# A change to a kernel

A Trainium2 kernel in raw Bass. Each change is traced through the code before it is run; then its result is given, and at the end why.

## The inputs

From the reference program:

~~~python
D_MODEL = 1024
BATCH = 1
SEQ = 256
DEPTH = 4
N_MIXERS = 3
N_CONV_LAYERS = (DEPTH + 2) // 3
N_POOL_LAYERS = (DEPTH + 1) // 3
N_ATTN_LAYERS = DEPTH // 3
CONV_WIDTH = 3
POOL_WINDOWS = (2, 4, 8, 16)
N_POOL_GROUPS = len(POOL_WINDOWS)
POOL_GROUP_CH = D_MODEL // N_POOL_GROUPS
HEAD_DIM = 128
N_HEADS = D_MODEL // (2 * HEAD_DIM)
Q_BLOCK = 128
NUM_BUCKETS = 32
MAX_DISTANCE = 128
D_FF = ((8 * D_MODEL // 3 + 255) // 256) * 256
EPS = 1e-6
DEPTH_2 = 2
D_MIX = D_MODEL
ATT_HEAD_DIM = 64
ATT_WIDTH = D_MIX // 2
ATT_HEADS = ATT_WIDTH // ATT_HEAD_DIM
DILATED_GROUPS = ((128, 1), (512, 4), (2048, 16))
ROPE_THETA = 500000.0
ROPE_DIM = ATT_HEAD_DIM // 4
MLSTM_WIDTH = D_MIX - ATT_WIDTH
MLSTM_HEADS = 4
MLSTM_HEAD_DIM = MLSTM_WIDTH // MLSTM_HEADS
MLSTM_CHUNK = 64
CONV_WIDTH_2 = 5
N_GATES = 4
IN_WIDTH = 3 * ATT_WIDTH + 4 * MLSTM_WIDTH + N_GATES * MLSTM_HEADS
D_FF_2 = ((8 * D_MODEL // 3 + 127) // 128) * 128
N_NORMS = 6
NORM_EPS = 1e-6
NEG_BIG = -1e30
def setup_inputs(seed=0):
    out = dict(first_inputs(seed))
    for name, value in second_inputs(seed + 1).items():
        if name != "x":
            out[name + "_2"] = value
    return out
def setup_inputs(seed=0):
    import zlib
    import numpy as np
    out = dict(_drawn_inputs(seed))
    spreads = {}
    factors = {'conv_b_2': 8.0}
    for name, (base, spread) in spreads.items():
        noise = np.random.default_rng([zlib.crc32(name.encode()), seed]).standard_normal(out[name].shape)
        drawn = base * np.exp(spread * noise) if base else spread * noise
        out[name] = __import__('jax').numpy.asarray(drawn.astype(out[name].dtype))
    for name, factor in factors.items():
        out[name] = (out[name] * factor).astype(out[name].dtype)
    return out
~~~

## The kernel

This version passes the check below. Parts that the changes do not touch are left out, as marked.

~~~python
from contextlib import ExitStack
import numpy as np
import concourse.bass as bass
from concourse import mybir
F32 = mybir.dt.float32
F32R = mybir.dt.float32r
ALU = mybir.AluOpType
ACT = mybir.ActivationFunctionType
AX = mybir.AxisListType
P = 128
S = 256
H = S // P
D = 1024
KC = D // P
FF = 2816
W = 256
# ... lines 17 to 75 left out
    at, cols, parts = {}, 0, []
    for name, a in t.items():
        a = np.asarray(a, np.float32).reshape(P, -1)
        at[name] = (cols, a.shape[1])
# ... lines 80 to 92 left out
def plan_stages():
    kinds = ["conv", "ffn", "pool", "ffn", "attn", "ffn", "conv", "ffn",
             "ffn", "mix", "ffn", "ffn", "mix", "ffn"]
    stages, u0 = [], 0
    for n, kind in enumerate(kinds):
        st = {"kind": kind, "n": n, "u0": u0, "half": n >= 8 and kind == "ffn"}
# ... lines 99 to 119 left out
    loads, slots, before, last = [], [], [], [None] * (HI_RING + 1)
    for st in stages:
# ... lines 122 to 133 left out
class Seen:
    def __init__(self):
        self.n = {}
    def next(self, sem, k=1):
        self.n[sem.name] = self.n.get(sem.name, 0) + k
        return self.n[sem.name]
    def skip(self, sem, k):
        self.n[sem.name] = self.n.get(sem.name, 0) + k
    def now(self, sem):
        return self.n.get(sem.name, 0)
def build(nc, a, tab_at, tables, out, only=None):
    stages, total_units = plan_stages()
    hi_slot, hi_before, loaded_at = plan_units(stages)
    if only:
        stages = stages[:only]
# ... lines 149 to 153 left out
    def chunks(ap):
        return ap.rearrange("(c p) n -> p c n", p=P)
# ... lines 156 to 166 left out
    with ctx:
        def sb(name, shape, dt=F32, scope=ctx):
            return scope.enter_context(nc.sbuf_tensor(name, shape, dt))
        def sem(name):
            return ctx.enter_context(nc.semaphore(name))
# ... lines 172 to 176 left out
        Y = sb("Y", [P, H, D])
# ... lines 178 to 211 left out
        with ExitStack() as g:
            pool_y = sb("pool_y", [P, H, D], scope=g)
            sb("below_windows", [P, D], scope=g)
            windows = sb("windows", [P, H, 4, S], scope=g)
            pool_scale = sb("pool_scale", [P, D], scope=g)
        with ExitStack() as g:
            qT = sb("qT", [P, KC, S], scope=g)
            kT = sb("kT", [P, KC, S], scope=g)
            v_tok = sb("v_tok", [P, H, D], scope=g)
# ... lines 221 to 223 left out
            subln = sb("subln", [P, W], scope=g)
# ... lines 225 to 234 left out
        with ExitStack() as g:
            mqk = sb("mqk", [P, 8, S], scope=g)
            v_ext = sb("v_ext", [P, H, 4, 130], scope=g)
            out_gate = sb("out_gate", [P, H, 512], scope=g)
            with ExitStack() as early:
# ... lines 240 to 247 stand in the diff
            rope_c = sb("rope_c", [P, 2, S], scope=g)
            rope_s = sb("rope_s", [P, 2, S], scope=g)
# ... lines 250 to 260 stand in the diff
            gates = sb("gates", [P, H, 2, 2, 4], scope=g)
            f_abs = sb("f_abs", [P, H, 2, 4], scope=g)
            f_exp = sb("f_exp", [P, H, 2, 4], scope=g)
            f_ln = sb("f_ln", [P, H, 2, 4], scope=g)
            logf = sb("logf", [P, H, 2, 4], scope=g)
            cum = sb("cum", [P, H, 2, 4], scope=g)
            src = sb("src", [P, H, 2, 4], scope=g)
            decay = sb("decay", [P, 2, 4, S + P], scope=g)
# ... lines 269 to 274 stand in the diff
            cell_sum = sb("cell_sum", [P, 8], scope=g)
            cell_mean = sb("cell_mean", [P, 8], scope=g)
            cell_rstd = sb("cell_rstd", [P, 8], scope=g)
            a_prob = [sb(f"a_prob{i}", [P, H, S], scope=g) for i in range(3)]
            run_src = a_prob[0][0:4, :, :]
# ... lines 280 to 291 stand in the diff
        def pair(b):
            return psum[:, b, :].rearrange("p (c n) -> p c n", c=2)
        def acc(h):
            return psum[:, 2 * h:2 * h + 2, :].rearrange("p b n -> p (b n)")
# ... lines 296 to 312 left out
        in_read = sem("in_read")
# ... lines 314 to 325 left out
        pool_step = sem("pool_step")
        start_done = sem("start_done")
        bias_copied = sem("bias_copied")
# ... lines 329 to 334 stand in the diff
        lg_done = sem("lg_done")
        mx_ready = sem("mx_ready")
        ex_ready = sem("ex_ready")
# ... lines 338 to 346 left out
        wg_ready = sem("wg_ready")
# ... lines 348 to 356 left out
        rope_done = sem("rope_done")
# ... lines 358 to 370 left out
        def _(sp):
            def load(u, source):
                if u >= LO_RING:
                    sp.wait_ge(unit_used, u - LO_RING + 1)
                dst = raw[u % LO_RING][:].rearrange("p (c n) -> p c n", c=source.shape[1])
                sp.dma_start(dst, source).then_inc(raw_loaded[u % LO_RING], 16)
# ... lines 377 to 452 left out
            for h in range(H):
                sp.wait_ge(x_ready, 2 * H * (len(stages) - 1) + 2 * (h + 1))
# ... lines 455 to 457 left out
        def _(pe):
# ... lines 459 to 474 left out
            def arriving_rows(u, dst, h, ks, first, last):
                hi, lo = [w.rearrange("p (k n) -> p k n", k=len(ks))
                          for w in (w_hi[hi_slot[u]][:], w_lo[u % LO_RING][:])]
                rows = slice(h * P, (h + 1) * P)
# ... lines 479 to 492 left out
            def token_half(u, b, h, within=None):
                hi, lo = unit_there(u, KC)
                rows = slice(h * P, (h + 1) * P)
# ... lines 496 to 508 left out
            def pair_part(u, b, h, within=None):
                hi, lo = unit_there(u + b, KC // 2)
                rows = slice(h * P, (h + 1) * P)
# ... lines 512 to 540 left out
            def out_half(u, x_hi, x_lo, h, first, last, between=None):
                hi, lo = unit_there(u, 2)
                rows = slice(h * P, (h + 1) * P)
# ... lines 544 to 585 left out
            def ffn(u):
                def part(i, b, h, rows_come=False, low_last=False):
                    v = block_units(u, i)[b]
                    dst = bank(4 + 2 * (i % 2) + h)
                    rows = slice(h * P, (h + 1) * P)
# ... lines 591 to 666 left out
            def pool(u):
# ... lines 668 to 692 left out
                for h in range(H):
                    rows = slice(h * P, (h + 1) * P)
# ... lines 695 to 707 left out
            def attn(u):
                b_in, b_at = seen.now(in_read), seen.now(at_ready)
                def logits(hd):
                    if hd:
                        pe.wait_ge(mx_ready, seen.next(mx_ready, 2))
                    pe.wait_ge(in_read, b_in + ATTN_UNITS.index(("k", hd)) + 1)
# ... lines 714 to 744 left out
                for n in range(3, 12):
                    pe.wait_ge(in_read, b_in + n - 1)
# ... lines 747 to 778 left out
            def mix(u):
                b_in, b_rope, b_at, b_head, b_num, b_mx = (seen.now(s) for s in (
                    in_read, rope_done, at_ready, head_ready, num_read, mx_ready))
                def gate_rows(h, part):
                    G = pair(7)[0:16, :, :]
                    rows = slice(h * P, (h + 1) * P)
                    for k in range(part * KC // 2, (part + 1) * KC // 2):
                        pe.matmul(G[:, :, rows], wg_hi[:, k, :], xT[:, k, :, rows], start=k == 0, stop=False,
                                  skip_group_check=True)
# ... lines 788 to 797 left out
                pe.wait_ge(wg_ready, seen.next(wg_ready))
# ... lines 799 to 825 left out
                def rotate(n):
                    pe.wait_ge(in_read, b_in + n + 3)
                    if n >= 2:
                        pe.wait_ge(rope_done, b_rope + n - 1)
                    pe.matmul(bank((3, 7)[n % 2]), rot[:], rope[n % 2].rearrange("p c n -> p (c n)"),
                              start=True, stop=True).then_inc(rope_rot, 1)
                def key_query(hd):
                    if hd % 2 == 0:
                        pe.wait_ge(conv_out, seen.next(conv_out, 2))
                    for s in range(2):
                        mm = pe.matmul(pair(6)[:, s, :], mqk[:, 4 + hd, s * P:(s + 1) * P],
                                       mqk[:, hd, :], start=True, stop=True)
                    mm.then_inc(kq_done, 1)
                def sums(n):
# ... lines 840 to 843 left out
                    if n == 4:
                        pe.wait_ge(in_read, b_in + 12)
                    full, part = (0, 1) if d == 0 else (1, 0)
                    for h in range(H):
                        dst = bank(3 if n < 7 else 7)[:, h * 130:h * 130 + 130]
                        two = h == (1 if d == 0 else 0)
                        mm = pe.matmul(dst, wmat[n % 2][:, h * P:(h + 1) * P], v_ext[:, full, hd, :],
                                       start=True, stop=not two)
                        if two:
                            mm = pe.matmul(dst, wmat[n % 2][:, S:S + P], v_ext[:, part, hd, :],
                                           start=False, stop=True)
                    mm.then_inc(num_done, 1)
# ... lines 856 to 867 stand in the diff
                    if hd:
                        pe.wait_ge(at_ready, b_at + hd)
                    if hd == 7:
                        pe.wait_ge(in_read, b_in + 13)
                    for k in range(2):
                        for h in range(H):
                            mm = pe.transpose(pair(1 if hd < 7 else 4)[:, k, h * P:(h + 1) * P],
                                              a_prob[hd % 3][:, h, k * P:(k + 1) * P], ident[:])
                    mm.then_inc(at_done, 1)
                def head_out(hd):
                    pe.wait_ge(at_ready, b_at + hd + 1)
                    if hd in (2, 4):
                        pe.wait_ge(head_ready, b_head + hd // 2)
                    if hd == 4:
# ... lines 882 to 891 stand in the diff
                        if h == 0:
                            pe.wait_ge(in_read, b_in + max(n - 1, 2))
                        return feature_half(u + n, 4 + n % 2, h)
                    if n % 2 == 0:
                        pe.wait_ge(in_read, b_in + (9 + h if n == 10 else 11 + h))
# ... lines 897 to 957 left out
            pe.transpose(bank(7)[:, P:P + 16], rows_b[:], ident[0:16, 0:16]).then_inc(start_done, 1)
            for st in stages:
                {"ffn": ffn, "conv": conv, "pool": pool, "attn": attn, "mix": mix}[st["kind"]](st["u0"])
                if st["n"] == 0:
                    pe.wait_ge(bias_loaded, seen.next(bias_loaded, 16 * 2))
                    pe.matmul(bank(7)[0:4, :], relb[:], hot[:], start=True, stop=True).then_inc(start_done, 1)
        @block.scalar
        def _(act):
# ... lines 966 to 968 left out
            def copy(dst, source, **kw):
                return act.activation(dst, source, ACT.Copy, **kw)
            def split(u):
# ... lines 972 to 974 left out
                copy(w_hi[hi_slot[u]][:], raw[u % LO_RING][:]).then_inc(hi_ready, 1)
# ... lines 976 to 981 left out
            def load_gain(dst, st, which, loaded):
                g = norm_gain(st, which).rearrange("(a n) -> a n", a=1)
                act.dma_start(dst[:], g.broadcast_to([P, D])).then_inc(loaded, 16)
# ... lines 985 to 990 left out
            def transposed(h):
                for b in range(2):
                    act.wait_ge(xnT_done, seen.next(xnT_done))
                    copy(xT_hi[:, 4 * b:4 * b + 4, h * P:(h + 1) * P],
                         bank(2 * h + b).rearrange("p (k n) -> p k n", k=4)).then_inc(xt_hi, 1)
            def ffn(st):
# ... lines 997 to 999 left out
                for i in range(FFN_STEPS):
# ... lines 1001 to 1016 left out
                    copy(h_hi[h_slot(i)][:], h_turned[:]).then_inc(hh_ready, 1)
                    advance(min(second + 7, end + 2))
                seen.skip(prod_ready, 2 * FFN_STEPS)
            def conv(st):
                u = st["u0"]
                seen.skip(pads_ready, 1)
                for i in range(D // W):
# ... lines 1024 to 1026 left out
                    copy(gate[:], psum[:, 4:6, 0:W] if i == 0 else pair(4)).then_inc(gate_ready, 1)
                    advance(u + CONV_WITHIN[i])
                    if i == 0:
                        act.wait_ge(prodT_done, seen.next(prodT_done))
                        copy(u_pad[:, :, 1:1 + S], pair(4)).then_inc(u_ready, 1)
                    act.wait_ge(full_ready, seen.next(full_ready))
                    copy(h_hi[i % H_BUFFERS][:], h_full[:]).then_inc(hh_ready, 1)
                seen.skip(prod_ready, 1)
            def pool(st):
                advance(st["u0"] + 3)
                for g in range(4):
                    act.wait_ge(xnT_done, seen.next(xnT_done))
                    copy(xT_hi[:, 2 * g:2 * g + 2, :], pair(4 + g)).then_inc(xt_hi, 1)
                if st is not stages[-1]:
                    load_gain(gain_pre, stages[st["n"] + 1], 0, gain_pre_loaded)
            def attn(st):
# ... lines 1043 to 1050 left out
                def turned(hd):
                    act.wait_ge(at_done, seen.next(at_done))
                    copy(aT[hd % 2][:], pair(0 if hd < 3 else 6)).then_inc(at_ready, 1)
# ... lines 1054 to 1061 left out
                def high_part(hd):
                    act.wait_ge(xnT_done, seen.next(xnT_done))
                    copy(xT_hi[:, 2 * hd:2 * hd + 2, :], pair(4 + hd % 2)).then_inc(xt_hi, 1)
# ... lines 1065 to 1067 left out
                for n in range(12):
# ... lines 1069 to 1081 left out
                    e.then_inc(in_read, 1)
# ... lines 1083 to 1102 left out
            def mix(st):
# ... lines 1104 to 1106 left out
                b_in, b_conv = seen.now(in_read), seen.now(conv_sum)
# ... lines 1108 to 1114 left out
                def decays(n):
# ... lines 1116 to 1119 left out
                    for cols, s in ((slice(0, S), full), (slice(S, S + P), part)):
# ... lines 1121 to 1129 left out
                def heads_result(j):
                    act.wait_ge(pv_done, seen.next(pv_done, 2))
                    copy(out_hi[:, j, :], psum[:, 2, 0:S]).then_inc(xt_hi, 1)
                def pair_result(n, h):
                    part, c = MIX_UNITS[n]
# ... lines 1135 to 1141 stand in the diff
                def turned(hd):
                    act.wait_ge(at_done, seen.next(at_done))
                    copy(a_probT[hd % 2][:], pair(1 if hd < 7 else 4)).then_inc(at_ready, 1)
                advance(u + 3)
                for n in range(14):
# ... lines 1147 to 1153 left out
                    b = pair(4 + n % 2)
# ... lines 1155 to 1159 left out
                    elif part in ("aq", "ak"):
                        if n >= 4:
                            act.wait_ge(rope_done, seen.next(rope_done))
                        e = copy(rope[(n - 2) % 2], b)
# ... lines 1164 to 1170 left out
                    if 2 <= n < 10:
                        e.then_inc(in_read, 1)
                    if n == 1:
                        act.wait_ge(g_done, seen.next(g_done))
                        copy(gate_parts, pair(7)[0:16, :, :]).then_inc(gate_copied, 1)
                    if n in MIX_CONV_UNITS:
                        act.wait_ge(in_read, b_in + n + 1)
# ... lines 1178 to 1203 left out
                act.wait_ge(in_read, seen.next(in_read, 14))
# ... lines 1205 to 1207 left out
                copy(out_hi[:, 3, :], psum[:, 5, 0:S]).then_inc(xt_hi, 1)
                advance(u + 18)
                for b in range(2):
                    act.wait_ge(xnT_done, seen.next(xnT_done))
                    copy(xT_hi[:, 4 + 2 * b:6 + 2 * b, :], pair(6 + b)).then_inc(xt_hi, 1)
# ... lines 1213 to 1275 left out
        def _(dve):
            seen = Seen()
            cursor = [0]
            def link(ins):
                ins.then_inc(dve_step, 1)
                dve.wait_ge(dve_step, seen.next(dve_step))
            def f32(ap):
                return ap.bitcast(F32)
            def split(u):
                dve.wait_ge(hi_ready, u + 1)
                dve.tensor_tensor(w_lo[u % LO_RING][:], raw[u % LO_RING][:], f32(w_hi[hi_slot[u]][:]),
                                  ALU.subtract).then_inc(lo_ready, 1)
# ... lines 1288 to 1293 left out
            def scaled_rows(h):
                if h == 0:
                    dve.wait_ge(gain_pre_loaded, seen.next(gain_pre_loaded, 16))
                for b in range(2):
                    c = slice(b * 512, (b + 1) * 512)
                    dve.tensor_tensor(Y[:, h, c], X[:, h, c], gain_pre[:, c], ALU.mult).then_inc(xn_ready, 1)
# ... lines 1300 to 1307 left out
            def transposed(h):
                for b in range(2):
                    dve.wait_ge(xt_hi, seen.next(xt_hi))
                    cols = slice(h * P, (h + 1) * P)
                    dve.tensor_tensor(xT_lo[:, 4 * b:4 * b + 4, cols],
                                      bank(2 * h + b).rearrange("p (k n) -> p k n", k=4),
                                      f32(xT_hi[:, 4 * b:4 * b + 4, cols]), ALU.subtract).then_inc(xt_ready, 1)
            def low_of_h(i, source):
                dve.wait_ge(hh_ready, seen.next(hh_ready))
                i = h_slot(i)
                dve.tensor_tensor(h_lo[i][:], source, f32(h_hi[i][:]), ALU.subtract).then_inc(h_ready, 1)
            def turn_product(products):
                dve.wait_ge(prod_ready, products)
                rows = prod.rearrange("p h (c n) -> p h c n", c=2)
                cols = h_turned[:].rearrange("p c (h n) -> p h c n", h=H)
                for i in range(4):
                    for j in range(4):
                        ins = dve.transpose(cols[32 * j:32 * j + 32, :, :, 32 * i:32 * i + 32],
                                            rows[32 * i:32 * i + 32, :, :, 32 * j:32 * j + 32])
                ins.then_inc(hT_ready, 1)
# ... lines 1328 to 1347 left out
            def depthwise(dst, other, source, taps, width, k0, t0=0):
                for t in range(t0, width):
                    to = dst if (width - 1 - t) % 2 == 0 else other
                    frm = other if to is dst else dst
                    for c in range(2):
                        tap = taps(t, k0 + c)
                        x = source[:, c, t:t + S]
                        if t == 0:
                            ins = dve.tensor_scalar(to[:, c, :], x, tap, None, ALU.mult)
                        else:
                            ins = dve.scalar_tensor_tensor(out=to[:, c, :], in0=x, scalar=tap, in1=frm[:, c, :],
# ... lines 1359 to 1362 left out
            def conv(st):
# ... lines 1364 to 1368 left out
                for i in range(D // W):
# ... lines 1370 to 1373 left out
                    if i == 0:
                        dve.tensor_tensor(prod[:], gate[:], psum[:, 4:6, W:2 * W], ALU.mult).then_inc(prod_ready, 1)
                        advance(u + CONV_WITHIN[i])
                    else:
                        dve.tensor_tensor(u_pad[:, :, 1:1 + S], gate[:], pair(5), ALU.mult).then_inc(u_ready, 1)
# ... lines 1379 to 1382 left out
                    dve.tensor_tensor(h_full[:], conv_a[:], pair(6 + i % 2), ALU.mult).then_inc(full_ready, 1)
                    low_of_h(i, h_full[:])
            def pool(st):
                advance(st["u0"] + 3)
                dve.wait_ge(mixer_loaded, seen.next(mixer_loaded, 16 * 2))
                for g in range(4):
                    dve.wait_ge(xt_hi, seen.next(xt_hi))
                    c = slice(2 * g, 2 * g + 2)
                    dve.tensor_tensor(xT_lo[:, c, :], pair(4 + g), f32(xT_hi[:, c, :]),
                                      ALU.subtract).then_inc(xt_ready, 1)
            def attn(st):
# ... lines 1394 to 1397 left out
                dve.tensor_tensor_reduce(lam_prod2[:], lam_in[:, 2, :], lam_in[:, 3, :], 1.0, 0.0,
                                         ALU.mult, ALU.add, lam[:, 1:2]).then_inc(lam_dot, 1)
# ... lines 1400 to 1403 left out
                def logits(p):
# ... lines 1405 to 1408 left out
                    for h in range(H):
                        ins = dve.tensor_tensor_reduce(b[:, h, :], pair(6 + p % 2)[:, h, :], bias[:, p // 2, h, :],
                                                       -1.0, 3e38, ALU.add, ALU.min, neg_max[:, p % 4, h:h + 1])
                    ins.then_inc(mx_ready, 1)
                def weights(hd):
# ... lines 1414 to 1417 left out
                    for h in range(H):
                        ins = dve.tensor_scalar(probs[e][:, h, :], probs[e][:, h, :], coef[:, hd % 2, 1, h:h + 1],
                                                None, ALU.mult)
                    link(ins)
                    for h in range(H):
                        ins = dve.scalar_tensor_tensor(out=probs[p][:, h, :], in0=probs[p][:, h, :],
                                                       scalar=coef[:, hd % 2, 0, h:h + 1], in1=probs[e][:, h, :],
                                                       op0=ALU.mult, op1=ALU.add)
                    ins.then_inc(a_ready, 1)
                def output(hd):
                    dve.wait_ge(ors_ready, seen.next(ors_ready))
                    for h in range(H):
                        ins = dve.scalar_tensor_tensor(out=Y[:, h, hd * W:(hd + 1) * W],
# ... lines 1431 to 1433 left out
                    ins.then_inc(o_ready, 1)
                def low_part(hd):
                    dve.wait_ge(xt_hi, seen.next(xt_hi))
                    c = slice(2 * hd, 2 * hd + 2)
                    dve.tensor_tensor(xT_lo[:, c, :], pair(4 + hd % 2), f32(xT_hi[:, c, :]),
                                      ALU.subtract).then_inc(xt_ready, 1)
# ... lines 1440 to 1458 left out
                output(3)
                advance(u + 17)
                low_part(3)
# ... lines 1462 to 1469 stand in the diff
                b_in, b_rope, b_g, b_step = (seen.now(s) for s in (in_read, rope_done, g_act, g_step))
                scale_k = float(P) ** -0.5
                def taps(t, k):
                    return small[:, c0 + t * KC + k:c0 + t * KC + k + 1]
                def logs():
                    dve.wait_ge(g_done, seen.next(g_done, 2))
                    for h in range(H):
                        ins = dve.tensor_tensor(gates[:, h].rearrange("p d k n -> p (d k n)"),
                                                bank(0)[:, 16 * h:16 * h + 16], gbias[:], ALU.add)
                    link(ins)
# ... lines 1480 to 1483 left out
                    dve.tensor_scalar(f_exp[:], f_exp[:], 1.0, None, ALU.add).then_inc(g_in, 1)
                    link(dve.tensor_scalar(f_abs[:], f_pre, 0.0, None, ALU.min))
                    dve.wait_ge(g_act, seen.next(g_act))
                    dve.tensor_tensor(logf[:], f_abs[:], f_ln[:], ALU.subtract).then_inc(g_step, 1)
                def sources():
                    dve.wait_ge(g_done, seen.next(g_done))
                    link(dve.tensor_copy(cum[:], bank(6)[:, 0:16].rearrange("p (h d n) -> p h d n", h=H, d=2)))
                    dve.tensor_tensor(src[:], gates[:, :, :, 0, :], cum[:], ALU.subtract).then_inc(g_step, 1)
                def running_maxima():
                    dve.wait_ge(g_done, seen.next(g_done))
                    link(dve.tensor_copy(run_src.rearrange("p d n -> p (d n)"), bank(2)[0:4, :]))
# ... lines 1495 to 1499 left out
                def stabilisers():
                    dve.wait_ge(g_done, seen.next(g_done))
                    dve.tensor_tensor(m_col[:], cum[:], bank(6)[:, 16:32].rearrange("p (h d n) -> p h d n", h=H, d=2),
                                      ALU.add).then_inc(g_in, 1)
                def mask_exponents(d):
# ... lines 1505 to 1508 left out
                    dve.tensor_tensor(decay[:, d, :, S:S + P], other, mask, ALU.add)
                    dve.tensor_tensor(own, own, mask, ALU.add).then_inc(late_added, 1)
# ... lines 1511 to 1517 left out
                def rotary_position(n):
                    dve.wait_ge(rope_rot, seen.next(rope_rot))
                    if n:
                        dve.wait_ge(rope_done, b_rope + n)
                    first = 0 if n % 2 == 0 else 2
                    k = 2 * (n // 2) + 4 * (n % 2)
                    for c in range(2):
                        dve.tensor_tensor(rope_s[:, c, :], bank((3, 7)[n % 2])[:, c * S:(c + 1) * S],
                                          rotary[:, first + 1, :], ALU.mult)
# ... lines 1527 to 1533 stand in the diff
                    if d == 0:
                        dve.wait_ge(kq_done, seen.next(kq_done))
                    b = pair(6)
                    full, part = (0, 1) if d == 0 else (1, 0)
                    other = slice(P, S) if d == 0 else slice(0, P)
                    dve.scalar_tensor_tensor(out=wmat[n % 2][:, 0:S], in0=b[:, full, :], scalar=scale_k,
                                             in1=decay[:, d, hd, 0:S], op0=ALU.mult, op1=ALU.mult)
                    dve.scalar_tensor_tensor(out=wmat[n % 2][:, S:S + P], in0=b[:, part, other], scalar=scale_k,
                                             in1=decay[:, d, hd, S:S + P], op0=ALU.mult,
                                             op1=ALU.mult).then_inc(w_ready, 1)
                def head_cell(n):
# ... lines 1545 to 1548 left out
                    O = bank(3 if n < 7 else 7)[:, 0:260].rearrange("p (h n) -> p h n", h=H)
                    link(dve.tensor_tensor(den_max[:, d, :].unsqueeze(2), O[:, :, P:P + 1],
                                           floor[:, :, d, hd:hd + 1], ALU.max))
                    link(dve.scalar_tensor_tensor(out=den[:, d, :].unsqueeze(2), in0=O[:, :, P:P + 1], scalar=-1.0,
                                                  in1=den_max[:, d, :].unsqueeze(2), op0=ALU.mult, op1=ALU.max))
                    link(dve.reciprocal(den_inv[:, d, :], den[:, d, :]))
                    for h in range(H):
                        dst = cell[:, h, hd * P:(hd + 1) * P]
                        if d == 0:
                            ins = dve.tensor_scalar(dst, O[:, h, 0:P], den_inv[:, d, h:h + 1], None, ALU.mult)
                        else:
                            ins = dve.scalar_tensor_tensor(out=dst, in0=O[:, h, 0:P], scalar=den_inv[:, d, h:h + 1],
                                                           in1=dst, op0=ALU.mult, op1=ALU.add)
                    ins.then_inc(num_read, 1)
                    dve.wait_ge(num_read, seen.next(num_read))
                def attn_logits(hd):
                    dve.wait_ge(lg_done, seen.next(lg_done))
                    if hd >= 3:
                        dve.wait_ge(at_done, seen.next(at_done))
                    if hd == 1:
                        dve.wait_ge(run_stored, seen.next(run_stored, 16))
                    b = a_prob[hd % 3]
                    for h in range(H):
                        ins = dve.tensor_tensor_reduce(b[:, h, :], pair(0)[:, h, :], none[:, h, :], -1.0, 3e38,
                                                       ALU.add, ALU.min, a_max[:, hd % 3, h:h + 1])
                    ins.then_inc(mx_ready, 1)
                def attn_weights(hd):
                    dve.wait_ge(ex_ready, seen.next(ex_ready))
                    b = a_prob[hd % 3]
                    for h in range(H):
                        ins = dve.tensor_tensor_reduce(b[:, h, :], b[:, h, :], count[:, h, :], 1.0, 0.0,
                                                       ALU.mult, ALU.add, a_sum[:, hd % 3, h:h + 1])
                    link(ins)
                    link(dve.reciprocal(a_inv[:, hd % 3, :], a_sum[:, hd % 3, :]))
                    for h in range(H):
                        ins = dve.tensor_scalar(b[:, h, :], b[:, h, :], a_inv[:, hd % 3, h:h + 1], None, ALU.mult)
                    ins.then_inc(a_ready, 1)
                def low_part(c, source):
                    dve.wait_ge(xt_hi, seen.next(xt_hi))
                    dve.tensor_tensor(xT_lo[:, c, :], source, f32(xT_hi[:, c, :]), ALU.subtract).then_inc(xt_ready, 1)
                def low_of_heads(j):
                    dve.wait_ge(xt_hi, seen.next(xt_hi))
                    dve.tensor_tensor(out_lo[:, j, :], psum[:, 2 if j < 3 else 5, 0:S], f32(out_hi[:, j, :]),
                                      ALU.subtract).then_inc(head_ready, 1)
                seen.skip(pads_ready, 1)
                advance(u + 3)
                for n in range(14):
# ... lines 1596 to 1600 left out
                        sources()
                    if n == 3:
                        running_maxima()
# ... lines 1604 to 1618 stand in the diff
                    if n < 13:
                        advance(u + n + 4)
                    if n == 1:
                        logs()
                    elif n == 4:
# ... lines 1624 to 1630 stand in the diff
                low_of_heads(2)
                link(dve.tensor_tensor(cell_sq, cell, cell, ALU.mult))
                dve.tensor_reduce(cell_sum[:], cell_sq.rearrange("p h (d n) -> p h d n", n=P), AX.X,
                                  ALU.add).then_inc(cell_ready, 1)
                dve.wait_ge(g_act, b_g + 4)
                for h in range(H):
                    ins = dve.tensor_tensor(out_gate[:, h, :], out_gate[:, h, :], cell_gain[:], ALU.mult)
                link(ins)
                low_of_heads(3)
                dve.wait_ge(cell_scaled, seen.next(cell_scaled))
                for h in range(H):
                    for hd in range(4):
                        c = slice(hd * P, (hd + 1) * P)
                        ins = dve.scalar_tensor_tensor(out=cell[:, h, c], in0=cell[:, h, c],
                                                       scalar=cell_rstd[:, 4 * h + hd:4 * h + hd + 1],
                                                       in1=out_gate[:, h, c], op0=ALU.mult, op1=ALU.mult)
                ins.then_inc(xn_ready, 1)
                advance(u + 17)
                for b in range(2):
                    low_part(slice(4 + 2 * b, 6 + 2 * b), pair(6 + b))
                advance(u + 18)
                seen.skip(in_read, 14)
                seen.skip(rope_done, 4)
# ... lines 1654 to 1668 left out
            for st in stages:
# ... lines 1670 to 1677 left out
                for h in range(H):
                    for b in range(2):
                        c = slice(b * 512, (b + 1) * 512)
                        if st["kind"] == "pool":
# ... lines 1682 to 1689 left out
                            ins = dve.tensor_tensor(pool_y[:, h, c], Y[:, h, c], gain_post[:, c], ALU.mult)
                        else:
                            dve.wait_ge(ss_ready, seen.next(ss_ready))
                            ins = dve.scalar_tensor_tensor(out=Y[:, h, c], in0=bank(2 * h + b),
# ... lines 1694 to 1696 left out
                    if h == 1 and st["n"] == 0:
                        dve.wait_ge(start_done, seen.next(start_done))
                        dve.tensor_copy(bias_row[:], bank(7)[0:4, :]).then_inc(bias_copied, 1)
                    dve.wait_ge(rstd_ready, seen.next(rstd_ready))
                    scaled = pool_y if st["kind"] == "pool" else Y
                    for b in range(2):
                        c = slice(b * 512, (b + 1) * 512)
                        dve.scalar_tensor_tensor(out=X[:, h, c], in0=scaled[:, h, c], scalar=rstd[:, h:h + 1],
                                                 in1=X[:, h, c], op0=ALU.mult, op1=ALU.add).then_inc(x_ready, 1)
# ... lines 1706 to 1723 left out
        def _(pool):
            seen = Seen()
            def link(ins):
                ins.then_inc(pool_step, 1)
                pool.wait_ge(pool_step, seen.next(pool_step))
            def rstd_of(sums, means, dst, width, signal):
                link(pool.tensor_scalar(means, sums, 1.0 / width, EPS, ALU.mult, ALU.add))
                pool.tensor_tensor(dst, means, minus_half[:, 0:dst.shape[1]], ALU.pow).then_inc(signal, 1)
            def norm(col):
                pool.wait_ge(ss_ready, seen.next(ss_ready))
                link(pool.tensor_scalar(mean[:, col:col + 1], ssum[:, col:col + 1], EPS, None, ALU.add))
                pool.wait_ge(ss_ready, seen.next(ss_ready))
                link(pool.tensor_tensor(mean[:, col:col + 1], mean[:, col:col + 1],
                                        ssum[:, col + 4:col + 5], ALU.add))
# ... lines 1738 to 1741 left out
            def load(dst, source):
                pool.dma_start(dst, source).then_inc(mixer_loaded, 16)
            def table(name, rows=P):
                c0, n = tab_at[name]
                return tables[0:rows, c0:c0 + n]
            def set_margins(st):
                if st["kind"] == "conv":
                    pool.memset(u_pad[:, :, 0:1], 0.0)
                    pool.memset(u_pad[:, :, S + 1:S + 2], 0.0).then_inc(pads_ready, 1)
                elif st["kind"] == "mix":
                    for c in cbuf:
# ... lines 1753 to 1758 stand in the diff
                pool.wait_ge(run_stored, seen.next(run_stored, 16))
                for d in range(2):
                    pool.dma_start(decay[:, d, :, 0:S], bass.AP(run_line.tensor, d * S, [[0, P], [2 * S, 4], [1, S]])
                                   ).then_inc(rows_loaded[d], 16)
            def load_constants(st):
                kind, l = st["kind"], st["layer"]
                if kind == "pool":
                    load(windows[:].rearrange("p h g n -> p (h g n)"), table("windows"))
                    load(pool_scale[:], row(a["pool_scale"][0], D))
                elif kind == "attn":
                    load(subln[:], row(a["attn_subln_g"][0], W))
                    for n, name in enumerate(("lambda_q1", "lambda_k1", "lambda_q2", "lambda_k2")):
                        load(lam_in[:, n, :], row(a[name][0], P))
                    for h in range(H):
# ... lines 1773 to 1781 stand in the diff
                    load(count[:].rearrange("p a n -> p (a n)"), table("count"))
                    load(none[:].rearrange("p a n -> p (a n)"), table("none"))
                    load(cell_gain[:], row(a["mlstm_norm_gain_2"][l], 512))
            link(pool.memset(minus_half[:], -0.5))
            for h in range(H):
                norm(2 + h)
            set_margins(stages[0])
            pool.dma_start(hot[:], tables[0:NB, tab_at["bucket"][0]:tab_at["bucket"][0] + 2 * S]
                           ).then_inc(bias_loaded, 16)
            pool.dma_start(relb[:], a["rel_bias"]).then_inc(bias_loaded, 16)
            for st in stages:
                if st["kind"] == "attn":
                    for hd in range(4):
# ... lines 1795 to 1800 stand in the diff
                new = None if st is stages[-1] else stages[st["n"] + 1]
                order = (0, 1) if new is None else (0, 1, 2, 3) if new["kind"] == "ffn" else (0, 2, 1, 3)
                for col in order:
                    norm(col)
                    if col == 1 and new is not None:
                        set_margins(new)
                if new is not None:
                    if st["n"] == 0:
# ... lines 1809 to 1811 left out
                        for hd in range(4):
                            pool.wait_ge(lo_ready, stages[1]["u0"] + 3 * (hd + 1))
# ... lines 1814 to 1816 left out
                    if st["n"] + 2 < len(stages) and stages[st["n"] + 1]["kind"] == "ffn":
                        pool.wait_ge(lo_ready, stages[st["n"] + 1]["u0"] + QUIET_UNIT)
                        load_constants(stages[st["n"] + 2])
    return nc
_INS = ["x", "norm_g", "conv_w_in", "conv_w", "conv_w_out", "pool_w", "pool_scale", "attn_w_qkv", "attn_w_o",
        "lambda_q1", "lambda_k1", "lambda_q2", "lambda_k2", "attn_subln_g", "rel_bias", "ffn_w_gate", "ffn_w_up",
        "ffn_w_down", "norm_gain_2", "ffn_w_in_2", "ffn_w_out_2", "mix_w_in_2", "conv_w_2", "conv_b_2",
# ... lines 1824 to 1842 left out
~~~

## The check

Each version is built for the chip and then run in the instruction-level simulator with its race detector on. The run must end, and the outputs must be finite and agree with the reference within bounds. A version can fail by a data race, a semaphore race, a deadlock, NaN or inf, wrong values, a read of memory that it has not written, or a refusal by the build. The simulator fills memory that was never written with NaN and refuses most reads of bytes that still belong to an earlier tile.

## Change 1, to the kernel above

~~~diff
--- before.py
+++ after.py
@@ -240,8 +240,9 @@
                 aqk = sb("aqk", [P, 8, S], scope=early)
             out_hi = sb("out_hi", [P, 4, S], F32R, g)
             out_lo = sb("out_lo", [P, 4, S], F32R, g)
-            av = sb("av", [P, H, 512], scope=g)
             cbuf = [sb(f"cbuf{i}", [P, 2, S + 4], scope=g) for i in range(2)]
+            av_wide = sb("av_wide", [P, 4, H, 192], scope=g)
+            av = [av_wide[:, :, h, :].rearrange("p j (a n) -> p j a n", a=3)[:, :, 0:3:2, :] for h in range(H)]
             conv_tmp = sb("conv_tmp", [P, 2, S], scope=g)
             heads_out = sb("heads_out", [P, 4, S], scope=g)
             rope = [heads_out[:, 2 * i:2 * i + 2, :] for i in range(2)]
@@ -250,11 +251,9 @@
             cell_gain = sb("cell_gain", [P, 512], scope=g)
             rotary = sb("rotary", [P, 4, S], scope=g)
             rot = sb("rot", [P, P], scope=g)
-            tri = sb("tri", [P, 3, P], scope=g)
             late = sb("late", [P, 2, P], scope=g)
             count = sb("count", [P, H, S], scope=g)
             none = sb("none", [P, H, S], scope=g)
-            wg = sb("wg", [P, KC, 16], scope=g)
             wg_hi = sb("wg_hi", [P, KC, 16], F32R, g)
             wg_lo = sb("wg_lo", [P, KC, 16], F32R, g)
             gbias = sb("gbias", [P, 16], scope=g)
@@ -269,6 +268,7 @@
             m_col = sb("m_col", [P, H, 2, 4], scope=g)
             floor = sb("floor", [P, H, 2, 4], scope=g)
             wmat = [sb(f"wmat{i}", [P, S + P], scope=g) for i in range(2)]
+            tri = wmat[0][:].rearrange("p (a n) -> p a n", a=3)
             den = sb("den", [P, 2, H], scope=g)
             den_max = sb("den_max", [P, 2, H], scope=g)
             den_inv = sb("den_inv", [P, 2, H], scope=g)
@@ -280,12 +280,14 @@
             run_max = a_prob[1][0:4, :, :]
             gate_parts = a_prob[2][0:16, :, :]
             a_probT = [sb(f"a_probT{i}", [P, 2, S], scope=g) for i in range(2)]
+            wg = a_probT[1][:, 0, 0:KC * 16].rearrange("p (k n) -> p k n", k=KC)
             a_max = sb("a_max", [P, 3, H], scope=g)
             a_sum = sb("a_sum", [P, 3, H], scope=g)
             a_inv = sb("a_inv", [P, 3, H], scope=g)
         prod = h_full
         cell = Y[:, :, 0:512]
         cell_sq = Y[:, :, 512:D]
+        aq_odd = Y[:, :, 512:D].rearrange("p j (c n) -> p j c n", c=2)
         psum = ctx.enter_context(nc.psum_tensor("psum", [P, 8, 512], F32))
         def bank(b):
             return psum[:, b, :]
@@ -329,6 +331,7 @@
         scratch_stored = sem("scratch_stored")
         mixer_loaded = sem("mixer_loaded")
         pads_ready = sem("pads_ready")
+        zeros_ready = sem("zeros_ready")
         y_ready = sem("y_ready")
         lam_dot = sem("lam_dot")
         lam_exp = sem("lam_exp")
@@ -856,12 +859,14 @@
                 def head_logits(hd):
                     if hd:
                         pe.wait_ge(mx_ready, b_mx + hd)
+                    if hd == 0:
+                        pe.wait_ge(zeros_ready, seen.next(zeros_ready))
                     if hd % 4 == 0:
                         pe.wait_ge(rope_done, b_rope + 2 + hd // 2)
-                    r = slice(64 * (hd % 2), 64 * (hd % 2) + 64)
-                    for h in range(H):
-                        mm = pe.matmul(pair(0)[:, h, :], aqk[r, hd // 2, h * P:(h + 1) * P],
-                                       aqk[r, 4 + hd // 2, :], start=True, stop=True)
+                    for h in range(H):
+                        rows = slice(h * P, (h + 1) * P)
+                        q = aq_odd[:, hd // 4, hd // 2 % 2, rows] if hd % 2 else aqk[:, hd // 2, rows]
+                        mm = pe.matmul(pair(0)[:, h, :], q, aqk[:, 4 + hd // 2, :], start=True, stop=True)
                     mm.then_inc(lg_done, 1)
                 def turn_weights(hd):
                     pe.wait_ge(a_ready, seen.next(a_ready))
@@ -882,10 +887,11 @@
                         pe.wait_ge(in_read, b_in + 12)
                     elif hd == 6:
                         pe.wait_ge(in_read, b_in + 14)
-                    r0 = 64 * (hd % 2)
+                    beside = slice(64 * (hd % 2), 64 * (hd % 2) + P)
                     for k in range(2):
-                        mm = pe.matmul(psum[r0:r0 + 64, 2 if hd < 6 else 5, 0:S], av[:, k, hd * 64:(hd + 1) * 64],
-                                       a_probT[hd % 2][:, k, :], start=k == 0, stop=k == 1)
+                        mm = pe.matmul(psum[:, 2 if hd < 6 else 5, 0:S], av_wide[:, hd // 2, k, beside],
+                                       a_probT[hd % 2][:, k, :], start=hd % 2 == 0 and k == 0,
+                                       stop=hd % 2 == 1 and k == 1, skip_group_check=True)
                     mm.then_inc(pv_done, 1)
                 def part_of(n, h):
                     if n < 10:
@@ -1135,7 +1141,8 @@
                     if part == "mo":
                         e = copy(out_gate[:, h, :], bank(4 + h))
                     else:
-                        copy(av[:, h, c * W:(c + 1) * W], bank(4 + h)[:, 0:W])
+                        copy(av[h][:, 2 * c:2 * c + 2],
+                             bank(4 + h)[:, 0:W].rearrange("p (j a n) -> p j a n", j=2, a=2))
                         e = copy(v_ext[:, h, 2 * c:2 * c + 2, 0:P],
                                  bank(4 + h)[:, W:2 * W].rearrange("p (d n) -> p d n", d=2))
                     e.then_inc(in_read, 1)
@@ -1462,8 +1469,8 @@
                 seen.skip(at_done, 2)
             def gate_weights():
                 dve.wait_ge(mixer_loaded, seen.next(mixer_loaded, 16 * MIX_LOADS))
-                link(dve.tensor_copy(wg_hi[:], wg[:]))
-                dve.tensor_tensor(wg_lo[:], wg[:], f32(wg_hi[:]), ALU.subtract).then_inc(wg_ready, 1)
+                link(dve.tensor_copy(wg_hi[:], wg))
+                dve.tensor_tensor(wg_lo[:], wg, f32(wg_hi[:]), ALU.subtract).then_inc(wg_ready, 1)
             def mix(st):
                 u = st["u0"]
                 c0 = CONV_ROWS + st["layer"] * 5 * KC
@@ -1527,7 +1534,12 @@
                     for c in range(2):
                         ins = dve.tensor_tensor(rope_c[:, c, :], rope[n % 2][:, c, :], rotary[:, first, :], ALU.mult)
                     link(ins)
-                    dve.tensor_tensor(aqk[:, k:k + 2, :], rope_c[:], rope_s[:], ALU.add).then_inc(rope_done, 1)
+                    if n % 2:
+                        ins = dve.tensor_tensor(aqk[:, k:k + 2, :], rope_c[:], rope_s[:], ALU.add)
+                    else:
+                        dve.tensor_tensor(aqk[0:64, k:k + 2, :], rope_c[0:64], rope_s[0:64], ALU.add)
+                        ins = dve.tensor_tensor(aq_odd[64:P, n // 2, :, :], rope_c[64:P], rope_s[64:P], ALU.add)
+                    ins.then_inc(rope_done, 1)
                 def weights(n):
                     hd, d = n // 2, n % 2
                     dve.wait_ge(dec_ready, seen.next(dec_ready))
@@ -1604,15 +1616,19 @@
                     if n == 5:
                         stabilisers()
                         attn_weights(0)
+                    if n == 6:
+                        attn_logits(1)
                     if 3 <= n < 7:
                         rotary_position(n - 3)
+                    if n == 6:
+                        attn_weights(1)
                     if 9 <= n < 13:
                         weights(2 * (n - 9))
                     if n >= 10:
                         head_cell(2 * (n - 10) + 1)
                     if 9 <= n < 13:
                         weights(2 * (n - 9) + 1)
-                    if 6 <= n < 13:
+                    if 7 <= n < 13:
                         attn_logits(n - 5)
                     if n in (8, 10):
                         low_of_heads((n - 8) // 2)
@@ -1624,7 +1640,7 @@
                         attn_logits(0)
                         for d in range(2):
                             mask_exponents(d)
-                    if 6 <= n < 13:
+                    if 7 <= n < 13:
                         attn_weights(n - 5)
                     if n in MIX_CONV_UNITS[:-1]:
                         q_or_k_conv(MIX_CONV_UNITS.index(n))
@@ -1753,6 +1769,12 @@
                         pool.memset(c[:, :, 0:2], 0.0)
                         pool.memset(c[:, :, S + 2:S + 4], 0.0)
                     pool.memset(v_ext[:, :, :, P:P + 2], 1.0).then_inc(pads_ready, 1)
+            def zeros_between_heads(st):
+                earlier = sum({"attn": 12, "mix": 14}.get(s["kind"], 0) for s in stages[:st["n"]])
+                pool.wait_ge(in_read, earlier + 3)
+                pool.memset(aqk[64:P, 0:4, :], 0.0)
+                pool.memset(aq_odd[0:64, :, :, :], 0.0)
+                pool.memset(av_wide[:, :, :, 64:P], 0.0).then_inc(zeros_ready, 1)
             def decay_exponents():
                 pool.wait_ge(g_step, seen.next(g_step, 3))
                 pool.dma_start(run_line, run_max).then_inc(run_stored, 16)
@@ -1773,9 +1795,9 @@
                         load(bias[:, :, h, :], bass.AP(scratch.tensor, S - 1 - h * P,
                                                        [[2 * S, P], [P * (2 * S + 1), 4], [1, S]]))
                 elif kind == "mix":
-                    load(wg[:], chunks(a["mix_w_in_2"][l])[:, :, 3584:3600])
+                    load(wg, chunks(a["mix_w_in_2"][l])[:, :, 3584:3600])
                     load(gbias[:], row(a["gate_bias_2"][l].rearrange("g h -> (g h)"), 16))
-                    load(tri[:].rearrange("p a n -> p (a n)"), table("tri"))
+                    load(wmat[0][:], table("tri"))
                     load(late[:].rearrange("p a n -> p (a n)"), table("late"))
                     load(rotary[:].rearrange("p a n -> p (a n)"), table("rotary"))
                     load(rot[:], table("rot"))
@@ -1795,6 +1817,7 @@
                         pool.wait_ge(osq_ready, seen.next(osq_ready))
                         rstd_of(o_sum[:, hd % 2, :], o_mean[:, hd % 2, :], o_rstd[:, hd % 2, :], W, ors_ready)
                 elif st["kind"] == "mix":
+                    zeros_between_heads(st)
                     decay_exponents()
                     pool.wait_ge(cell_ready, seen.next(cell_ready))
                     rstd_of(cell_sum[:], cell_mean[:], cell_rstd[:], P, cell_scaled)
~~~

### Trace

1. Hunks in order.
- SBUF: `av` [P,H,512] becomes `av_wide` [P,4,H,192] with views `av[h]`; `tri` and `wg` lose their tensors and alias `wmat[0]` and `a_probT[1]`; `aq_odd` aliases `Y[:, :, 512:D]`, the bytes of `cell_sq`.
- New semaphore `zeros_ready`.
- PE `head_logits`: 128-row contraction, reads `aq_odd` for odd heads, waits `zeros_ready` at hd 0.
- PE `head_out`: 128-column stationary from `av_wide`, one accumulation group over a head pair in bank 2 or 5.
- ACT: copy into `av[h]`.
- DVE `gate_weights`: `wg` view. `rotary_position`: split write to `aqk[0:64]` and `aq_odd[64:P]`. Trip 6 reordered.
- Pool: `zeros_between_heads`, three memsets; loads into `wg` and `wmat[0]`.

2. Space per partition. `av_wide` is 4·2·192·4 = 6144 B against 4096 B, plus 2048. `tri` frees 1536 B, `wg` 512 B. Net zero in total. `wmat[0]` has S+P = 384 = 3·128 columns, which fits `tri`.

3. Layout of `av_wide`. `av[h]` is [P,4,2,64]: column blocks 0:64 and 128:192. ACT writes pair j = 2c, 2c+1 from 256 columns as (j a n), so head 2j lands in 0:64 and head 2j+1 in 128:192. The memset fills 64:128. Even hd: `beside` = 0:128 gives values in output partitions 0-63, zeros in 64-127. Odd hd: 64:192 gives zeros then values. The index `av_wide[:, hd // 2, k, beside]` takes k as the key half, as before.

4. PSUM group. hd even, k=0 has `start=True` on 128 partitions, columns 0:256. The Trainium skill, PSUM — Partial Sum Buffer, states that a first matmul clears the written-bits of the whole bank on the quadrants it writes. Does another start hit bank 2 between the even and odd head? A printed other user is `bank(2)[0:4, :]`, read by `running_maxima` at trip 3; `head_out(0)` waits `at_ready`, which follows `attn_weights(0)` at trip 5, so that group is over. Bank 5: `hd == 6` waits `in_read, b_in + 14`, after the last projection unit is read. The ACT readers wait `pv_done` in steps of 2.

5. Logits. Even n of `rotary_position` holds queries, k = 0 or 2. Even head: `aqk[:, hd//2]` has rows 0:64 real, 64:128 zero. Odd head: hd=1 reads `aq_odd[:,0,0]`, hd=3 `[:,0,1]`, hd=5 `[:,1,0]`, hd=7 `[:,1,1]`; `hd // 2 % 2` parses as (hd//2)%2. The writer uses `n // 2` = 0 for chunks 0,1 and 1 for chunks 2,3, matching. Both SBUF inputs of the new DVE add start at partition 64, the same quadrant. PE waits `rope_done` 2 at hd 0 and 4 at hd 4, covering the DVE halves; `zeros_ready` covers the zeros.

6. Pool wait value. `in_read` rises 12 per attn and 14 per mix (`seen.skip(in_read, 14)`). First mix (n=9): 12+3 = 15. Second (n=12): 12+14+3 = 29. Both equal b_in+3. `rotate(0)` waits `b_in + 0 + 3` for the copy at ACT trip 2, so units 0 and 1 give two increments each or in total two; the count +3 is the unit-2 copy. `zeros_ready` rises once per mix and PE counts once per mix.

7. Does the memset of `aq_odd[0:64]` strike Y while it is live? `normed_rows` writes Y and PE transposes it at the stage start; the unit-2 projection needs xT of both halves, which comes through `xt_hi` and `xt_ready` after those transposes. `in_read` ≥ b_in+3 follows. The earlier `x_ready` reads of Y precede `normed_rows`. For `aqk`, older tenants belong to prior stages, which end before this stage's norm. The `early` scope shares bytes; lines 240-247 show only `aqk` in it, and `out_hi`, `out_lo` (4096 B each) are allocated after it closes, covering the 8192 B of `aqk` if it is alone. The rest of that scope is left out.

8. Correction to the overlap: `out_hi` [P,4,S] occupies the bytes of `aqk[:, 0:4]` if `aqk` starts the scope, and `out_lo` those of `aqk[:, 4:8]`. `heads_result(j)` writes chunk j after `pv_done` of pair j, so after logits 2j+1; chunk j of q and k is then dead. The odd head no longer reads `aqk[:, j]` as query but still reads key chunk 4+j before its `head_out`. In the second mix the memset re-zeroes rows 64:128 under the name `aqk` and DVE rewrites 0:64, so every byte read is rewritten first.

9. `cell_sq` against `aq_odd`. `dve.tensor_tensor(cell_sq, cell, cell, ...)` overwrites Y[512:D] after the loop. The last PE read is `head_logits(7)`; DVE `attn_logits(7)` at trip 12 waits `lg_done` first. `cell` uses columns 0:512, disjoint. Pool's memset precedes through `zeros_ready`, PE, `lg_done`.

10. Three memsets, one increment. The Trainium skill, GPSIMD Engine Reference, warns that consecutive Pool instructions do not order different cores. Each core serves its own 16 partitions in order, and the last memset spans all 128 partitions, so its completion needs all eight cores past their earlier shares. No Pool read crosses cores. Memsets start at partitions 64 and 0. Pool and ACT write disjoint columns of `av_wide`; Pool and DVE write disjoint partitions of `aqk`.

11. `tri` in `wmat[0]`. First overwrite is `weights(0)` at trip 9. `tri` feeds the cumulative-sum matmuls (left out), whose results DVE awaits by `g_done` in `sources`, `running_maxima`, `stabilisers` by trip 5. The reload for the second mix is issued during the preceding ffn after `lo_ready` reaches that ffn's `u0 + QUIET_UNIT`, a whole stage after `sums` last read it; the `sums` reads are followed by `num_done` waits on DVE.

12. `wg` in `a_probT[1]`, 128 columns. Read by `gate_weights` after `mixer_loaded`; `wg_ready` precedes the gate matmuls, and `turned(1)` writes `a_probT[1]` after `at_done`, later on the PE chain. The number of loads is unchanged, so `MIX_LOADS` holds.

13. DVE order at trip 6: `attn_logits(1)`, `rotary_position(3)`, `attn_weights(1)`. Deadlock question: logits(1) now precedes rotary(3). `head_logits(1)` needs `mx_ready` 1 (trip 4) only. `rotate(3)` needs `in_read` b_in+6 and `rope_done` 2, neither dependent on DVE trip 6. `attn_weights(1)` now comes before `advance(u + 10)`; it needs `ex_ready` from ACT, and ACT's split of unit u+9 needs its load and slot releases by PE. If PE blocked on that unit's low part before... PE at that point needs units up to u+6, and trip 5 advanced those below u+9. The PE and ACT interleaving is left out. Pool: `zeros_between_heads` blocks before `decay_exponents`, waiting on unit 2, which needs nothing further from Pool; `g_step` 3 comes later in the gate chain. `attn_logits(1)` waits `run_stored`, issued after that.

14. Weighing. No printed line yields a certain fault. Possible ones, in order: a cycle from the trip-6 reorder through unprinted PE/ACT order; a start in bank 2 inside a head-pair group; an ownership complaint on `aqk` bytes shared with `out_hi`. The riskiest new access is the Pool memset into `aq_odd` in Y, closed by `pool.wait_ge(in_read, earlier + 3)` before and `pe.wait_ge(zeros_ready, ...)` after. The forecast is a pass.

Verdict before the run: it passes the check (chance of passing: 66 in 100).

### Result

The version failed with a data race.

~~~text
RaceCondition: Serialization hazard (Pool instruction with Q7 core 0 writing SBUF partitions 64-79 then Pool instruction with Q7 core 4 writing SBUF partitions 64-79): the earlier instruction is Pool instruction #163 and engine Pool is only synchronized with Pool instructions through #162 when the current instruction issues; two Q7 cores both reading, or both writing, the same 16 SBUF partitions at the same time can corrupt data and hang the Pool engine (seen on trn2 hardware). Make the Pool engine wait for the earlier instruction's completion before it issues the current one.
Earlier instruction:
I-19534 :  PL Memset wait:S[in_read]>=15 out=[dt.float32@aqk_set+131072:[[2048, 64], [1, 1024]]] mode=Const constant=0 
Current instruction:
I-19536 :  PL Memset out=[dt.float32@av_wide_set+64:[[1536, 128], [192, 8], [1, 64]]] mode=Const constant=0  update:S[zeros_ready]++1
~~~

## Trying a fix

The message names the first and third memsets of `zeros_between_heads`. `pool.memset(aqk[64:P, 0:4, :], 0.0)` is Pool instruction #163, the one that waits for `in_read` at 15. Q7 cores count from the operand's start partition, so core 0 writes partitions 64-79, cores 1 to 3 the rest. `av_wide[:, :, :, 64:P]` starts at partition 0, so core 4 writes 64-79, and nothing holds it back from #163, since Pool is synchronized only through #162. The same holds for all 64 upper partitions. The second memset, `aq_odd[0:64]`, starts at 0 and meets the third with the same cores, so it is sound. A repair can supply a Pool wait on #163's completion. `link` on that memset does this, and covers both mixes; reordering leaves the start partitions different.

~~~diff
--- before.py
+++ after.py
@@ -1773,5 +1773,5 @@
                 earlier = sum({"attn": 12, "mix": 14}.get(s["kind"], 0) for s in stages[:st["n"]])
                 pool.wait_ge(in_read, earlier + 3)
-                pool.memset(aqk[64:P, 0:4, :], 0.0)
+                link(pool.memset(aqk[64:P, 0:4, :], 0.0))
                 pool.memset(aq_odd[0:64, :, :, :], 0.0)
                 pool.memset(av_wide[:, :, :, 64:P], 0.0).then_inc(zeros_ready, 1)
~~~

`link` makes Pool wait on `pool_step` until the upper half of `aqk` is written, so neither later memset can meet it. The count stays right, because `seen.next(pool_step)` follows every increment in program order. No space changes, and no other engine is needed for that wait, so it adds no cycle. The risk left is a fault that this one hid, likely in the bytes shared by `aqk` and `aq_odd` or in the reordered trip 6. Chance of passing: 80 in 100.

The patched version passed the check.

The run confirms that one wait after the `aqk` memset is enough; it was not made on a chip. The patch cures the fault. It also holds back the `aq_odd` memset, which needed no wait, since it writes partitions 0-63 and the `aqk` one writes 64-127. The forecast's "bytes shared by `aqk` and `aq_odd`" is false: `aq_odd` aliases `Y[:, :, 512:D]`, and `aqk` lies in the `early` scope, whose bytes `out_hi` and `out_lo` can reuse. The printed lines show no other place to mend.

## Why change 1 failed

The rule comes from the message: two Q7 cores must not both write, or both read, the same 16 partitions at once, and different tensors do not excuse it. Before the change, the printed unlinked memsets of `set_margins` all spanned 128 partitions from 0, so each partition group kept its core. The message reports corruption and hangs seen on trn2 hardware, so on a chip the failing version could give wrong data or hang.

The trace in hindsight. Step 10 visited the place and closed it wrongly. "Each core serves its own 16 partitions in order" does not hold for an operand that starts at partition 64, and "No Pool read crosses cores" is true but leaves two writes by different cores untested. The step even noted "Memsets start at partitions 64 and 0" and drew nothing from that, although `link` exists on Pool for such waits and the step itself cited the warning that consecutive Pool instructions do not order different cores. Step 14 then named the `aq_odd` memset as riskiest and gave only its cross-engine waits; its opening, "No printed line yields a certain fault", was false. The wait values 15 and 29 of step 6 hold. The three possible faults of step 14 lie in lines that the patched version keeps, and none showed in its run. Two lesser slips did not bear on the result. Step 7 says that the rest of the `early` scope is left out, but `aqk` is all of it. Step 10's "disjoint partitions of `aqk`" holds only for chunks 0:4, since DVE writes the key chunks 4:8 on all partitions, though the bytes are still disjoint.

To carry over. When a change adds Pool compute instructions, adjacent or not, whose operands start at different partitions, such as 64 and 0, check whether different Q7 cores touch a common 16-partition group, even in different tensors and with only writes or only reads. If so, look for a wait on the earlier instruction's completion between them.
